# A change to a kernel

A Trainium2 kernel in raw Bass. Each change is traced through the code before it is run; then its result is given, and at the end why.

## The inputs

From the reference program:

~~~python
D_MODEL = 1024
BATCH = 1
SEQ = 128
DEPTH = 2
DEC_BATCH = 1
DEC_SEQ = 256
PAST_LEN = 128
GRID_W = 64
N_EVEN = (DEPTH + 1) // 2
N_ODD = DEPTH // 2
EPS = 1e-6
GN_EPS = 64e-5
ROPE_BASE = 10000.0
Q_BLOCK = 128
H_A = 4
DK_A = 64
DV_A = 128
ALPHA_RANK = 16
GATE_NORM = 16.0
CHUNK = 64
H_B = 8
N_B = 64
W_LORA = 64
A_LORA = 64
G_LORA = 128
H_C = 8
Q_RANK = 256
KV_RANK = 128
NOPE_C = 64
ROPE_C = 32
DV_C = 64
H_D = 4
DH_D = 64
DV_D = 128
N_EXPERTS = 16
N_GROUPS = 4
EXPERTS_PER_GROUP = N_EXPERTS // N_GROUPS
TOP_K = 2
D_FF_EXPERT = 512
MIX_WIDTH = H_A * DV_A + H_B * N_B
EVEN_SPLITS = (H_A * DK_A, H_A * DK_A, H_A * DV_A, H_A * DV_A, 2 * ALPHA_RANK,
               H_B * N_B, H_B * N_B, H_B * N_B, 2 * W_LORA, 2 * A_LORA, G_LORA)
ODD_SPLITS = (Q_RANK, KV_RANK, ROPE_C, H_D * 2 * DH_D, H_D * 2 * DH_D, H_D * DV_D)
EVEN_COLS = sum(EVEN_SPLITS)
ODD_COLS = sum(ODD_SPLITS)
kernel_name = 'hybrid_diffusion_prefix_trunk_step'
~~~

The reference program's inputs, by name, type and shape:

~~~text
x_prompt: float32 [1, 128, 1024]
x_sample: float32 [1, 256, 1024]
state_gla: float32 [1, 1, 2, 4, 64, 128]
state_rwkv: float32 [1, 1, 2, 8, 64, 64]
cache_mla_ckv: float32 [1, 1, 128, 128]
cache_mla_krope: float32 [1, 1, 128, 32]
cache_diff_k: float32 [1, 1, 4, 2, 128, 64]
cache_diff_v: float32 [1, 1, 4, 128, 128]
c: float32 [1, 1024]
c_ctx: float32 [1024]
norm_g: float32 [2, 2, 1024]
w_mod: float32 [2, 1024, 6144]
b_mod: float32 [2, 6144]
ev_w_in: float32 [1, 1024, 3488]
gla_a_up: float32 [1, 2, 16, 256]
gla_a_b: float32 [1, 2, 256]
gla_o_g: float32 [1, 128]
rw_w0: float32 [1, 2, 512]
rw_w2: float32 [1, 2, 64, 512]
rw_a0: float32 [1, 2, 512]
rw_a2: float32 [1, 2, 64, 512]
rw_g2: float32 [1, 128, 512]
rw_kk: float32 [1, 512]
rw_ka: float32 [1, 512]
rw_rk: float32 [1, 8, 64]
rw_gn_g: float32 [1, 512]
rw_gn_b: float32 [1, 512]
ev_w_out: float32 [1, 1024, 1024]
od_w_in: float32 [1, 1024, 1952]
mla_qa_g: float32 [1, 256]
mla_q_up: float32 [1, 256, 768]
mla_kva_g: float32 [1, 128]
mla_kv_up: float32 [1, 128, 1024]
mla_qn_g: float32 [1, 96]
mla_kn_g: float32 [1, 96]
diff_qn_g: float32 [1, 64]
diff_kn_g: float32 [1, 64]
diff_lam: float32 [1, 4, 64]
diff_subln_g: float32 [1, 128]
od_w_out: float32 [1, 1024, 1024]
moe_w_router: float32 [1024, 16]
moe_b_router: float32 [16]
moe_w_gate: float32 [2, 16, 1024, 512]
moe_w_up: float32 [2, 16, 1024, 512]
moe_w_down: float32 [2, 16, 512, 1024]
~~~

## The kernel

This version passes the check below. Parts that the changes do not touch are left out, as marked.

~~~python
import math
from contextlib import ExitStack
import concourse.bass as bass
from concourse import mybir
F32 = mybir.dt.float32
I32 = mybir.dt.int32
ALU = mybir.AluOpType
ACT = mybir.ActivationFunctionType
AX = mybir.AxisListType
P = 128
D = 1024
KD = D // P
TILES = 3
NTOK = TILES * P
# ... lines 15 to 17 left out
NE = 16
# ... lines 19 to 21 left out
CHUNK = KD * 512
EWL, EAA, EGL, EAL, EKB, ER, EQ, EK_, EVB, EV, EG, EVEN = 0, 128, 256, 384, 416, 928, 1440, 1696, 1952, 2464, 2976, 3488
# ... lines 24 to 37 left out
GRP = 32
SETS = 3
CAP = SETS * GRP
# ... lines 41 to 45 left out
YS = 768
FULL = 6
SMALL = 2 * GRP
XROW = FULL * CAP + (NE - FULL) * SMALL
NX = 9
ROWS = XROW + NX * CAP
# ... lines 52 to 69 left out
def bc(ap, axis, n):
    a = ap.unsqueeze(axis)
    shape = list(a.shape)
    shape[axis] = n
    return a.broadcast_to(shape)
def build(nc, io, known):
    seen = {}
    count = {"pe": 0, "act": 0, "dve": 0, "pool": 0}
    with ExitStack() as ctx:
        def sb(name, cols, rows=P):
            return ctx.enter_context(nc.sbuf_tensor(name, [rows, cols], F32))
        sems = {}
        def sem(name):
            if name not in sems:
                sems[name] = ctx.enter_context(nc.semaphore(name))
            return sems[name]
        for e in count:
            sem(e)
        def tick(engine, *name):
            count[engine] += 1
            if name:
                seen[name] = (engine, count[engine])
            return sem(engine), 1
        def when(*name):
            engine, value = known.get(name, ("pe", 1)) if known is not None else ("pe", 1)
            if known and name not in known:
                raise KeyError(name)
            return sem(engine), value
# ... lines 98 to 105 left out
        PB = ctx.enter_context(nc.psum_tensor("PB", [P, 8, 512], F32))
# ... lines 107 to 109 left out
        hT = sb("hT", KD * NTOK)
# ... lines 111 to 113 left out
        mulA = sb("mulA", 4 * KD * 2)
        scT = sb("scT", KD * 32)
        small = sb("small", 256)
        brout = sb("brout", 16)
        wrout = sb("wrout", KD * NE)
        gatek = sb("gatek", 2 * TILES)
        rows_i = ctx.enter_context(nc.sbuf_tensor("rows_i", [P, 2 * TILES], I32))
        xtab = ctx.enter_context(nc.sbuf_tensor("xtab", [P, 32], I32))
        Xd = nc.dram_tensor("dispatched", (ROWS, D), F32, kind="Internal").ap()
        Yd = nc.dram_tensor("expert_out", (ROWS, D), F32, kind="Internal").ap()
# ... lines 124 to 128 left out
        xv = x[:, :].rearrange("p (t d) -> p t d", t=TILES)
# ... lines 130 to 132 left out
        gatev = gate[:, :].rearrange("p (c s d) -> p c s d", c=2, s=2)
        mrow = gate[:, 0:D].rearrange("p (b n) -> p b n", b=2)
        scTv = scT[:, :].rearrange("p (k c) -> p k c", c=32)
        zeros = gate[:, D:2 * D]
# ... lines 137 to 141 left out
            def take(words):
                a = pos[0]
                pos[0] += words
                assert pos[0] <= arena_words, pos[0]
                return arena[:, a:a + words]
            return take
        take = carve(0)
        E = take(2 * EVEN).rearrange("p (t n) -> p t n", t=2)
# ... lines 150 to 177 left out
        def place(h):
# ... lines 179 to 192 left out
        take = carve(0)
# ... lines 194 to 223 left out
        take = carve(0)
        slots_x = take(3 * CHUNK)
        xb = take(2 * D).rearrange("p (b d) -> p b d", b=2)
# ... lines 227 to 229 left out
        hidT = take(2 * KF * CAP).rearrange("p (b n) -> p b n", b=2)
        yb = take(2 * YS).rearrange("p (b d) -> p b d", b=2)
# ... lines 232 to 241 stand in the diff
        PLACE = [(5, 0, 4), (2, 3, 1)]
        PLACE0 = (0, 1, 4)
        LOADS = (8, 9, 8, 8, 8, 7)
        def M(name):
            a, w = _M[name]
            return cmoe[:, a:a + w]
        def R(rows, name, lo=0, n=None):
# ... lines 249 to 254 left out
        mods_gap = [(1, 1), (1, 2), (1, 3)]
# ... lines 256 to 283 left out
        def steps_of(L, step, i, c):
            v = L["base"] + c + 1 + EARLY
            return L["S"][step], (v if i is None else i * L["k"] + v)
# ... lines 287 to 289 left out
        def stores_of(L, sems, base, i, c):
            v = base + 48 * (c // L["k"] + 1)
            return sems, (v if i is None else i * 48 + v)
        half = NE // 2
        w_place = [sem(f"expert_w_landed{s}") for s in range(6)]
        blk = steps("blk")
        x_land = [sem(f"x_landed{b}") for b in range(2)]
        y_st = [sem(f"y_stored{b}") for b in range(2)]
        base_loop, extra_loop = [], []
        for l in range(2):
# ... lines 300 to 309 stand in the diff
        def _(sp):
            owner = [None] * SLOTS
            def load(kind, src, name):
                s = where[name]
                if owner[s] is not None:
                    sp.wait_ge(*when(*owner[s]))
# ... lines 316 to 320 left out
            def weights(l, m, e, place, landed):
                sp.dma_start(wplace[place], io["w_moe"][l][m][bass.ds(e, 1)].rearrange("e p n -> (e p) n")).then_inc(landed, 16)
            def early(l, m, e, place):
                weights(l, m, e, place, w_place[place])
            def gate_w(L, l, i, c, b, e):
                sp.wait_ge(*steps_of(L, "ga", i, c - 2))
                weights(l, 0, e, PLACE[b][0], w_place[PLACE[b][0]])
            def up_w(L, l, i, c, b, e):
                sp.wait_ge(*steps_of(L, "gu", i, c - 2))
                weights(l, 1, e, PLACE[b][1], w_place[PLACE[b][1]])
            def down_w(L, l, i, c, b, e):
                sp.wait_ge(*steps_of(L, "dn", i, c - 2))
                weights(l, 2, e, PLACE[b][2], w_place[PLACE[b][2]])
            def expert(at):
                return nc.sync.value_load(xtab[0:1, at], min_val=0, max_val=NE - 1)
            def experts(l):
# ... lines 337 to 358 left out
                sp.wait_ge(*when("rows", l))
                e3, e4 = expert(slice(3, 4)), expert(slice(4, 5))
                sp.wait_ge(*steps_of(L, "ga", None, 0))
                early(l, 1, 2, 0)
                sp.wait_ge(*steps_of(L, "gu", None, 0))
                early(l, 2, 1, 1)
                gate_w(L, l, None, 3, 1, e3)
# ... lines 366 to 400 stand in the diff
                    load(*item)
            load(*stream[0])
            for t in range(TILES):
                sp.dma_start(xv[:, t, :], io["x"][t]).then_inc(sem("ld_x"), 16)
            load(*stream[1])
            sp.dma_start(cst[:, :], io["consts"]).then_inc(sem("ld_const"), 16)
# ... lines 407 to 413 stand in the diff
            for t in range(TILES):
                sp.wait_ge(*when("x_moe", 1, t))
                sp.dma_start(io["y"][t], xv[:, t, :]).then_inc(sem("st_y"), 16)
            sp.wait_ge(sem("st_y"), TILES * 16)
        @block.gpsimd
        def _(pool):
# ... lines 420 to 472 left out
            def prep(g, n, a, name, i):
                pool.wait_ge(*when(name, g, n))
                k = tok[n % 2]
                rows = kkn[:, i, :] if a == 0 else E[:, i, ER:ER + 512]
# ... lines 477 to 508 left out
            def experts(l):
# ... lines 510 to 521 left out
                pool.wait_ge(*steps_of(L, "xT_p", None, 1))
                pool.dma_start(xb[0:CAP, 1, :], Xd[3 * CAP:4 * CAP, :]).then_inc(x_land[1], 16)
                with pool.Fori(2, FULL // 2) as i:
                    for b in range(2):
                        pool.wait_ge(*steps_of(L, "xT_p", i, b - 2))
                        pool.dma_start(xb[0:CAP, b, :], Xd[bass.ds(i * 2 * CAP + b * CAP, CAP), :]).then_inc(x_land[b], 16)
                with pool.Fori(FULL // 2, half) as i:
                    for b in range(2):
# ... lines 530 to 540 stand in the diff
            meet(pool, "pool", "moe0")
            dma(rowsO, io["rows_odd"].partition_broadcast(P), "ld_odd")
# ... lines 543 to 561 left out
        def _(pe):
            reader = [None] * 8
# ... lines 564 to 567 left out
            def mm(out, lhsT, rhs, start=True, stop=True, **k):
                return nc.tensor.matmul(out, lhsT, rhs, start=start, stop=stop, **k)
            def tp(out, in_, n=P):
                return nc.tensor.transpose(out, in_, ident[0:n, 0:n])
# ... lines 572 to 574 left out
            def mod_rows(l, n, h, bank):
                w = slot[where[("modr", l, n)]]
                if h == 0:
                    chunk_landed("modr", l, n)
                    claim(bank, "mrow", l, n)
                for j in range(4):
                    ins = mm(PB[32 * j:32 * j + 32, bank, :], scTv[:, 4 * h + j, :], w[:, 4 * h + j, :], h == 0, h == 1)
                if h == 1:
                    ins.then_inc(*tick("pe", "modr", l, n))
            def mod_columns(l, n, bank, b, at=0):
                pe.wait_ge(*when("mrow", l, n))
                if at == 0:
                    claim(bank, "modT", l, n)
                reader[bank] = ("modT", l, n)
                for j in range(4):
                    ins = mm(PB[:, bank, at + 2 * j:at + 2 * j + 2], mrow[:, b, 128 * j:128 * j + 128], C("fold"))
                ins.then_inc(*tick("pe", "modp", l, n))
# ... lines 592 to 878 left out
            def solve(g, n):
# ... lines 880 to 901 left out
                for h in range(8):
                    both(lambda c, r: mm(PB[r, 0, 64 * h:64 * h + 64], k[r, 1, 64 * h:64 * h + 64], ident[r, r], h == 0, False,
                                         skip_group_check=True))
# ... lines 905 to 913 left out
                for q in range(2):
                    pe.wait_ge(*when("U", g, n, q))
                    for h in range(4 * q, 4 * q + 4):
                        both(lambda c, r: mm(PB[64 - 64 * c:128 - 64 * c, 2, 64 * h:64 * h + 64], k[r, 2, 64 * h:64 * h + 64],
                                             UU[r, place(h), :], False, False, skip_group_check=True))
                        both(lambda c, r: mm(PB[r, 3, 64 * h:64 * h + 64], masked(h, 0, 1)[r, :], UU[r, place(h), :], False, False,
                                             skip_group_check=True))
            def chain(g, n, step):
# ... lines 922 to 930 left out
                for h in range(8):
                    new = mm(PB[64 - 64 * c:128 - 64 * c, 2, 64 * h:64 * h + 64], MT[r, h, :], state[r, h, :], False, h == 7,
                             skip_group_check=True)
# ... lines 934 to 973 left out
            def rows_pick(L, l, c):
                pe.wait_ge(*when("hot", l, c))
                pe.wait_ge(*when("htok", l, TILES - 1))
                pe.wait_ge(*steps_of(L, "xT_v", None, c - 1))
                pe.wait_ge(*steps_of(L, "xT_a", None, c - 1))
                for k in range(KD):
                    for t in range(TILES):
# ... lines 981 to 993 stand in the diff
                n = lo.stop - lo.start
                for s, r in enumerate(rows):
                    mm(PB[GRP * s:GRP * s + GRP, bank, 0:n], r, w[:, lo], start, stop)
# ... lines 997 to 1002 left out
            def gate_up(L, i, c, b, cap, places=None):
# ... lines 1004 to 1019 left out
            def hidden_T(L, i, c, b, cap, ahead):
# ... lines 1021 to 1032 left out
            def down(L, i, c, b, cap):
                pe.wait_ge(*steps_of(L, "hT_v", i, c))
                pe.wait_ge(*steps_of(L, "y_a", i, c - 1))
                pe.wait_ge(*steps_of(L, "y_v", i, c - 1))
                pe.wait_ge(*loads_of(L, L["land"][b][2], L["land_base"][b][2], i, c))
                w = wplace[PLACE[b][2]].rearrange("p (k n) -> p k n", k=KF)
                for h in range(2):
                    lo, hi = (slice(FS * h, FS * h + FS), slice(YS + 128 * h, YS + 128 * h + 128)) if cap == CAP else \
                        (slice(256 * h, 256 * h + 256), slice(512 + 256 * h, 768 + 256 * h))
                    for k in range(KF):
# ... lines 1043 to 1048 stand in the diff
                    for b in banks:
                        if reader[b] is not None:
                            pe.wait_ge(*when(*reader[b]))
                        reader[b] = None
                def pair(i, caps, at=0):
                    for n in (1, 2):
                        c = at + n
                        if i is None and c == 1:
                            down(L, i, 0, 0, CAP)
                            pe.wait_ge(*steps_of(L, "hT_v", i, 0))
# ... lines 1059 to 1070 left out
                hidden_T(L, None, 0, 0, CAP, 1)
                gate_up(L, None, 1, 1, CAP)
                pair(None, lambda n: CAP)
# ... lines 1074 to 1102 stand in the diff
                    claim(4 + t % 2, "cqT", t)
                    for k in range(2):
                        tp(PB[:, 4 + t % 2, 128 * k:128 * k + 128], O[:, t, OCQ + 128 * k:OCQ + 128 * k + 128])
# ... lines 1106 to 1109 left out
                tp(PB[:, 5, 0:128], cckv).then_inc(*tick("pe", "cT", 3))
# ... lines 1111 to 1312 left out
        def _(act):
# ... lines 1314 to 1316 left out
            def fn(out, in_, f, *name, **k):
                step(nc.scalar.activation(out, in_, f, **k), *name)
# ... lines 1319 to 1333 left out
            def square(l, s, t, *ready):
                act.wait_ge(*when(*ready))
                fn(sqb, xv[:, t, :], ACT.Square, "sq", l, s, t, accum_out=small[:, t:t + 1])
                act.wait_ge(*when("var", "norm", l, s, t))
                fn(small[:, t:t + 1], small[:, t:t + 1], ACT.Sqrt, "root", "norm", l, s, t)
# ... lines 1339 to 1349 left out
            def modulated(l, s, tiles=range(TILES)):
                for t in tiles:
                    act.wait_ge(*when("xnT", l, s, t, 1))
                    cond = 0 if t == 0 else 1
                    for k in range(4, 8):
                        fn(hTv[:, k, t * P:(t + 1) * P], PB[:, 7, 128 * (k - 4):128 * (k - 4) + 128], ACT.Identity,
                           *(("hT", l, s, t, 1) if k == 7 else ()), scale=mulAv[:, l, s, k, cond:cond + 1],
                           bias=modTv[:, l, 24 * s + k, cond:cond + 1])
# ... lines 1358 to 1441 left out
            def mod_row(l, n, bank, b):
                act.wait_ge(*when("modr", l, n))
                fn(mrow[:, b, :], PB[:, bank, :], ACT.Copy, "mrow", l, n)
# ... lines 1445 to 1541 left out
            def rows_copy(L, i, c, b):
                act.wait_ge(*steps_of(L, "xT_p", i, c))
                act.wait_ge(*steps_of(L, "gu", i, c - L["k"]))
                nc.scalar.activation(xT[:, b, 0:4 * CAP], PB[:, 0, 0:4 * CAP], ACT.Copy).then_inc(L["S"]["xT_a"], 1)
            def silu(L, i, c, b, cap):
                act.wait_ge(*steps_of(L, "ga", i, c))
                act.wait_ge(*steps_of(L, "hid", i, c - L["k"]))
                n = FS if cap == CAP else FF // 2
# ... lines 1550 to 1556 stand in the diff
                act.wait_ge(*steps_of(L, "y_v", i, c))
                act.dma_start(Yd[row, 0:2 * n], yb[0:cap, b, 0:2 * n]).then_inc(L["stores"][0][b], 16)
                for h in range(2):
                    if cap == SMALL:
                        act.dma_start(Yd[row, 512 + 256 * h:768 + 256 * h], yb[SMALL:P, b, 256 * h:256 * h + 256])\
                            .then_inc(L["stores"][0][b], 16)
# ... lines 1563 to 1566 left out
            def experts(l):
# ... lines 1568 to 1573 left out
                with act.Fori(0, FULL // 2 - 1) as i:
                    for n in (1, 2):
                        rows_copy(L, i, n + 1, (n + 1) % 2)
                        store(L, i, n - 1, (n - 1) % 2, bass.ds(i * 2 * CAP + (n - 1) * CAP, CAP), CAP)
                        silu(L, i, n + 1, (n + 1) % 2, CAP)
                for c in (FULL - 1, FULL):
# ... lines 1580 to 1611 stand in the diff
            squares(0, 0)
            for n in range(EARLY_MODS):
                mod_row(0, n, n % 2, n % 2)
            act.wait_ge(*when("mulA", 0, 0))
            modulated(0, 0, (0,))
            for g, tiles in enumerate(((0,), (1, 2))):
# ... lines 1618 to 1650 left out
                if g == 0:
                    act.wait_ge(*when("zeros"))
# ... lines 1653 to 1655 left out
                for n in range(len(units[g])):
                    turns(g, n)
                    if n and first[n - 1]:
                        chain_out(g, n - 1)
# ... lines 1660 to 1666 stand in the diff
            act.wait_ge(*when("even", 1, 1))
            fn(tmpE[1], PB[:, 4, :], ACT.Copy, "gmc", 1, 0)
# ... lines 1669 to 1671 left out
            for l in range(2):
                if l == 1:
# ... lines 1674 to 1685 left out
                    for u in range(16, 48):
# ... lines 1687 to 1698 left out
                        scale = (96 if m < 8 else 64) ** -0.5
# ... lines 1700 to 1715 left out
                for t in range(TILES):
                    for b in range(2):
                        act.wait_ge(*when("htok_p", l, t, b))
                        fn(htok[:, t, 512 * b:512 * b + 512], PB[:, 2 * t + b, :], ACT.Copy, "htok_c", l, t, b)
# ... lines 1720 to 1736 stand in the diff
            def step(ins, *name):
                ins.then_inc(*tick("dve", *name))
                dve.wait_ge(sem("dve"), count["dve"])
            def tt(out, a, b, op, *name):
                step(V.tensor_tensor(out, a, b, op), *name)
            def ts(out, a, s1, s2, op0, op1, *name):
                step(V.tensor_scalar(out, a, s1, s2, op0, op1) if op1 is not None else
                     V.tensor_scalar(out, a, s1, None, op0), *name)
            def stt(out, a, s, b, op0, op1, *name):
                step(V.scalar_tensor_tensor(out=out, in0=a, scalar=s, in1=b, op0=op0, op1=op1), *name)
            def cp(out, a, *name):
                step(V.tensor_copy(out, a), *name)
            def red(out, a, *name, op=ALU.add):
                step(V.tensor_reduce(out, a, AX.X, op), *name)
# ... lines 1751 to 1755 left out
            def mod_chunk(l, n, bank, at=0):
                dve.wait_ge(*when("modp", l, n))
                tt(modTv[:, l, 4 * n:4 * n + 4, :], PB[:, bank, at:at + 8].rearrange("p (j c) -> p j c", c=2),
                   bc(cols[:, COL_BM + 48 * l + 4 * n:COL_BM + 48 * l + 4 * n + 4], 2, 2), ALU.add, "modT", l, n)
                for s in range(2):
                    if n == 6 * s + 3:
                        ng = bc(cols[:, COL_NG + 8 * (2 * l + s):COL_NG + 8 * (2 * l + s) + 8], 2, 2)
                        stt(mulAv[:, l, s, :, :], modTv[:, l, 24 * s + 8:24 * s + 16, :], 1.0, ng, ALU.add, ALU.mult,
                            "mulA", l, s)
# ... lines 1765 to 1790 left out
            def modulated(l, s, tiles=range(TILES)):
                for t in tiles:
                    cond = 0 if t == 0 else 1
                    dve.wait_ge(*when("xnT", l, s, t, 0))
                    for k in range(4):
                        ts(hTv[:, k, t * P:(t + 1) * P], PB[:, 6, 128 * k:128 * k + 128],
                           mulAv[:, l, s, k, cond:cond + 1], modTv[:, l, 24 * s + k, cond:cond + 1],
                           ALU.mult, ALU.add, *(("hT", l, s, t, 0) if k == 3 else ()))
# ... lines 1799 to 2009 left out
            def route(l):
                at = [0]
# ... lines 2012 to 2018 stand in the diff
                c1 = big[:, 0:192]
                v4 = lambda a: a.rearrange("p (g e) -> p g e", e=4)
                v44 = lambda a: a.rearrange("p (g e j) -> p g e j", e=4, j=4)
                v16 = lambda a: a.rearrange("p (t e) -> p t e", e=16)
# ... lines 2023 to 2045 left out
                tt(v16(gw), v16(gw), bc(rec[:, 0:TILES], 2, 16), ALU.mult)
# ... lines 2047 to 2057 stand in the diff
                ts(f0, rank, 0.5, None, ALU.is_lt, None)
                tt(f0, f0, mask, ALU.mult)
# ... lines 2060 to 2094 left out
                cp(xtab[:, 31:32], cum[:, 15:16])
                tt(big16, bc(rk, 1, 16), bc(M("pos"), 2, 16), ALU.is_equal)
# ... lines 2097 to 2102 stand in the diff
                V.tensor_copy(xT[:, b, 4 * CAP:8 * CAP], PB[:, 1, 0:4 * CAP]).then_inc(L["S"]["xT_v"], 1)
            def hidden(L, i, c, b, cap):
                dve.wait_ge(*steps_of(L, "silu", i, c))
                dve.wait_ge(*steps_of(L, "gu", i, c))
                dve.wait_ge(*steps_of(L, "hT_p", i, c - L["k"]))
                n = FS if cap == CAP else FF // 2
                V.tensor_tensor(hid[:, b, 0:n], sil[:, b, 0:n], PB[:, 4 + b, 0:n], ALU.mult).then_inc(L["S"]["hid"], 1)
            def hidden_copy(L, i, c, b, cap):
# ... lines 2111 to 2119 stand in the diff
                L = base_loop[l]
                hidden(L, None, 0, 0, CAP)
# ... lines 2122 to 2130 left out
                for c in (FULL - 1, FULL):
                    rows_copy(L, None, c + 1, (c + 1) % 2)
# ... lines 2133 to 2168 stand in the diff
                cos = bc(C("cos" + kind, w * (t - 1), w), 1, nh)
                sin = C("sin" + kind, w * (t - 1), w).rearrange("p (a b q) -> p a b q", a=2, b=2)
# ... lines 2171 to 2436 left out
            for l in range(2):
# ... lines 2438 to 2446 left out
                for t in range(TILES):
                    combine(l, t)
                    if t == 2:
# ... lines 2450 to 2459 stand in the diff
    a, b = np.arange(P)[:, None], np.arange(P)[None, :]
    same = (a // CH) == (b // CH)
# ... lines 2462 to 2493 left out
    for kind, dim in (("c", 32), ("d", 64)):
        half = dim // 2
# ... lines 2496 to 2570 left out
~~~

## The check

Each version is built for the chip and then run in the instruction-level simulator with its race detector on. The run must end, and the outputs must be finite and agree with the reference within bounds. A version can fail by a data race, a semaphore race, a deadlock, NaN or inf, wrong values, a read of memory that it has not written, or a refusal by the build. The simulator fills memory that was never written with NaN and refuses most reads of bytes that still belong to an earlier tile.

## Change 1, to the kernel above

~~~diff
--- before.py
+++ after.py
@@ -232,10 +232,14 @@
         cmoe = take(NMOE)
         route_w = take(1920)
         mask = small[:, 176:224]
-        yg = slots_x[:, 0:6 * D].rearrange("p (c d) -> p c d", c=6)
         htok = take(TILES * D).rearrange("p (t d) -> p t d", t=TILES)
         hot = take(2 * TILES * CAP).rearrange("p (e t n) -> p e t n", e=2, t=TILES)
-        hots = [hot[:, 0, :, :], hot[:, 1, :, :], route_w[:, 1600:1600 + TILES * CAP].rearrange("p (t n) -> p t n", t=TILES)]
+        hots = [hot[:, 0, :, :], hot[:, 1, :, :], None]
+        spread = take(3 * NTOK).rearrange("p (c n) -> p c n", c=3)
+        hots[2] = spread[:, 0, 0:TILES * CAP].rearrange("p (t n) -> p t n", t=TILES)
+        slotsT = [route_w[:, a:a + NTOK].rearrange("p (t n) -> p t n", t=TILES) for a in (300, 684, 1536)]
+        yg = [hT[:, :].rearrange("p (t d) -> p t d", t=TILES), htok]
+        LAST = NE - 3
         RING_OF = {5: 0, 0: 1, 2: 2}
         wplace = [ring[:, RING_OF[s] * CHUNK:(RING_OF[s] + 1) * CHUNK] if s in RING_OF else
                   slots_x[:, (1, 3, 4).index(s) * CHUNK:((1, 3, 4).index(s) + 1) * CHUNK] for s in range(6)]
@@ -300,10 +304,11 @@
             lead = {(0, 0): -16, (1, 2): 16}
             bases = [[16 * LOADS[PLACE[b][m]] * l + lead.get((b, m), 0) for m in range(3)] for b in range(2)]
             base_loop.append(loop(blk, l * NE, 2, [[w_place[s] for s in PLACE[b]] for b in range(2)], bases,
-                                  (x_land, [16 * ((half - 2) * l - 2), 16 * ((half - 1) * l - 1)]), (y_st, 48 * half * l + 48)))
+                                  (x_land, [16 * ((half - 2) * l - 2), 16 * ((half - 1) * l - 1)]),
+                                  (y_st, [48 * (half - 1) * l + 48, 48 * (half - 2) * l + 48])))
             ext = [sem(f"ext{l}_w_landed{m}") for m in range(3)]
             extra_loop.append(loop(steps(f"ext{l}"), 0, 1, [ext], [[0] * 3],
-                                   ([sem(f"ext{l}_x_landed")], [0]), ([sem(f"ext{l}_y_stored")], 48)))
+                                   ([sem(f"ext{l}_x_landed")], [0]), ([sem(f"ext{l}_y_stored")], [48])))
         units = [[(0, 0), (0, 1)], [(0, 0), (1, 1), (1, 0), (0, 1)]]
         block = ctx.enter_context(nc.Block())
         @block.sync
@@ -366,35 +371,40 @@
                 up_w(L, l, None, 3, 1, e3)
                 down_w(L, l, None, 2, 0, 2)
                 gate_w(L, l, None, 4, 0, e4)
-                with sp.Fori(1, half - 2) as i:
+                with sp.Fori(1, half - 3) as i:
                     es = [expert(bass.ds(i * 2 + n, 1)) for n in (1, 2, 3, 4)]
                     for n in range(2):
                         up_w(L, l, i, 2 + n, n, es[n + 1])
                         down_w(L, l, i, 1 + n, 1 - n, es[n])
                         gate_w(L, l, i, 3 + n, 1 - n, es[n + 2])
-                e13, e14, e15 = [expert(slice(n, n + 1)) for n in range(NE - 3, NE)]
+                e11, e12, e13, e14, e15 = [expert(slice(n, n + 1)) for n in range(NE - 5, NE)]
+                n_extra = nc.sync.value_load(xtab[0:1, 31:32], min_val=0, max_val=NX)
+                up_w(L, l, None, NE - 4, 0, e12)
+                down_w(L, l, None, NE - 5, 1, e11)
+                gate_w(L, l, None, NE - 3, 1, e13)
+                up_w(L, l, None, NE - 3, 1, e13)
+                down_w(L, l, None, NE - 4, 0, e12)
+                with sp.If(n_extra > 0):
+                    X = extra_loop[l]
+                    sp.wait_ge(*steps_of(L, "gu", None, NE - 4))
+                    sp.wait_ge(*steps_of(L, "dn", None, NE - 4))
+                    with sp.Fori(0, NX) as i:
+                        e = nc.sync.value_load(xtab[0:1, bass.ds(i + NE, 1)], min_val=0, max_val=NE - 1)
+                        for m in range(3):
+                            sp.wait_ge(*steps_of(X, ("ga", "gu", "dn")[m], i, -1))
+                            weights(l, m, e, PLACE[0][m], X["land"][0][m])
+                        sp.wait_ge(*steps_of(X, "xT_p", i, -1))
+                        sp.dma_start(htok[0:CAP, 0, :], Xd[bass.ds(i * CAP + XROW, CAP), :]).then_inc(X["rows"][0][0], 16)
+                    sp.wait_ge(*steps_of(X, "gu", None, NX - 1))
+                    sp.wait_ge(*steps_of(X, "dn", None, NX - 1))
+                gate_w(L, l, None, NE - 2, 0, e14)
                 up_w(L, l, None, NE - 2, 0, e14)
                 down_w(L, l, None, NE - 3, 1, e13)
                 gate_w(L, l, None, NE - 1, 1, e15)
                 up_w(L, l, None, NE - 1, 1, e15)
                 down_w(L, l, None, NE - 2, 0, e14)
                 down_w(L, l, None, NE - 1, 1, e15)
-                n_extra = nc.sync.value_load(xtab[0:1, 31:32], min_val=0, max_val=NX)
-                with sp.If(n_extra > 0):
-                    X = extra_loop[l]
-                    sp.wait_ge(*steps_of(L, "gu", None, NE - 1))
-                    sp.wait_ge(*steps_of(L, "dn", None, NE - 1))
-                    with sp.Fori(0, NX) as i:
-                        e = nc.sync.value_load(xtab[0:1, bass.ds(i + NE, 1)], min_val=0, max_val=NE - 1)
-                        for m in range(3):
-                            sp.wait_ge(*steps_of(X, ("ga", "gu", "dn")[m], i, -1))
-                            weights(l, m, e, PLACE[0][m], X["land"][0][m])
-                        sp.wait_ge(*steps_of(X, "xT_p", i, -1))
-                        sp.dma_start(xb[0:CAP, 0, :], Xd[bass.ds(i * CAP + XROW, CAP), :]).then_inc(X["rows"][0][0], 16)
-                    sp.wait_ge(*steps_of(X, "gu", None, NX - 1))
-                    sp.wait_ge(*steps_of(X, "dn", None, NX - 1))
                 if l:
-                    sp.wait_ge(*when("y_all", l))
                     return
                 for n, item in enumerate(stream[first:first + len(mods_gap)]):
                     sp.wait_ge(*steps_of(L, ("ga", "gu", "ga")[n], None, NE - (2, 2, 1)[n]))
@@ -407,7 +417,6 @@
             for item in stream[2:first]:
                 load(*item)
             experts(0)
-            sp.wait_ge(sem(f"combined{TILES - 1}"), 32)
             for item in stream[first + len(mods_gap):]:
                 load(*item)
             experts(1)
@@ -530,11 +539,13 @@
                         pool.wait_ge(*steps_of(L, "xT_p", i, b - 2))
                         pool.dma_start(xb[0:SMALL, b, :], Xd[bass.ds(i * 2 * SMALL + b * SMALL + FULL * GRP, SMALL), :])\
                             .then_inc(x_land[b], 16)
-                pool.wait_ge(*when("y_all", l))
+                pool.wait_ge(*when("extra_done", l))
+                for c in (LAST - 2, LAST - 1):
+                    pool.wait_ge(*stores_of(L, y_st[c % 2], L["stores"][1][c % 2], None, c))
                 for t in range(TILES):
                     for ch in range(2):
                         pool.indirect_dma_start(
-                            yg[:, 3 * ch + t, :], None, Yd,
+                            yg[ch][:, t, :], None, Yd,
                             bass.IndirectOffsetOnAxis(ap=rows_i[:, 3 * ch + t:3 * ch + t + 1], axis=0))\
                             .then_inc(sem(f"combined{t}"), 16)
             experts(0)
@@ -981,13 +992,13 @@
                         ins = mm(PB[:, k // 4, CAP * (k % 4):CAP * (k % 4) + CAP], htok[:, t, 128 * k:128 * k + 128],
                                  hots[c][:, t, :], t == 0, t == TILES - 1)
                 ins.then_inc(L["S"]["xT_p"], 1)
-            def rows_T(L, i, c, b):
+            def rows_T(L, i, c, b, rows=None):
                 pe.wait_ge(*loads_of(L, L["rows"][0][b], L["rows"][1][b], i, c))
                 pe.wait_ge(*steps_of(L, "xT_v", i, c - 1))
                 pe.wait_ge(*steps_of(L, "xT_a", i, c - 1))
                 pe.wait_ge(*steps_of(L, "hT_v", i, c - L["k"]))
                 for k in range(KD):
-                    ins = tp(PB[:, k // 4, CAP * (k % 4):CAP * (k % 4) + CAP], xb[0:CAP, b, 128 * k:128 * k + 128], CAP)
+                    ins = tp(PB[:, k // 4, CAP * (k % 4):CAP * (k % 4) + CAP], (rows or xb[0:CAP, b, :])[:, 128 * k:128 * k + 128], CAP)
                 ins.then_inc(L["S"]["xT_p"], 1)
             def strips(bank, stat, cap, w, lo, hi, start, stop):
                 rows = [stat[:, GRP * s:GRP * s + GRP] for s in range(cap // GRP)]
@@ -1043,6 +1054,23 @@
                         at = cap * k if cap == CAP else 128 * (k % 2) + 64 * (k // 2)
                         ins = strips(6 + h, hidT[:, b, at:at + cap], cap, w[:, k, :], lo, hi, k == 0, k == KF - 1)
                 ins.then_inc(L["S"]["dn"], 1)
+            def spread_T(l):
+                pe.wait_ge(*when("slotsT", l))
+                for n, bank in enumerate((1, 2, 4)):
+                    for t in range(TILES):
+                        ins = tp(PB[:, bank, 128 * t:128 * t + 128], slotsT[n][:, t, :])
+                    ins.then_inc(*tick("pe", "spreadT", l, n))
+            def combine(L, l, c):
+                n, b = c - LAST, c % 2
+                pe.wait_ge(*when("tokens_of", l, n))
+                pe.wait_ge(*steps_of(L, "y_a", None, c))
+                pe.wait_ge(*steps_of(L, "y_v", None, c))
+                for t in range(TILES):
+                    for h in range(2):
+                        r = slice(64 * h, 64 * h + 64)
+                        ins = mm(PB[:, 2 * t + h, :], spread[r, n, 128 * t:128 * t + 128], yb[r, b, 0:512], n == 0, n == 2,
+                                 skip_group_check=True)
+                    ins.then_inc(*tick("pe", "combine", l, n, t))
             def experts(l):
                 L = base_loop[l]
                 def banks_free(*banks):
@@ -1074,29 +1102,47 @@
                 with pe.Fori(1, FULL // 2 - 1) as i:
                     pair(i, lambda n: CAP)
                 pair(None, lambda n: CAP if n < 2 else SMALL, FULL - 2)
-                with pe.Fori(FULL // 2, half - 1) as i:
+                with pe.Fori(FULL // 2, half - 2) as i:
                     pair(i, lambda n: SMALL)
-                down(L, None, NE - 2, 0, SMALL)
-                hidden_T(L, None, NE - 1, 1, SMALL, 0)
-                down(L, None, NE - 1, 1, SMALL)
                 n_extra = nc.tensor.value_load(xtab[0:1, 31:32], min_val=0, max_val=NX)
+                down(L, None, LAST - 1, 0, SMALL)
                 with pe.If(n_extra > 0):
                     X = extra_loop[l]
-                    for step in ("hT_v", "y_a", "y_v"):
-                        pe.wait_ge(*steps_of(L, step, None, NE - 1))
+                    for step in ("y_a", "y_v"):
+                        pe.wait_ge(*steps_of(L, step, None, LAST - 1))
                     with pe.Fori(0, NX) as i:
-                        rows_T(X, i, 0, 0)
+                        rows_T(X, i, 0, 0, htok[0:CAP, 0, :])
                         gate_up(X, i, 0, 0, CAP)
                         hidden_T(X, i, 0, 0, CAP, 0)
                         down(X, i, 0, 0, CAP)
+                    for step in ("y_a", "y_v"):
+                        pe.wait_ge(*steps_of(X, step, None, NX - 1))
+                rows_T(L, None, LAST + 1, 0)
+                hidden_T(L, None, LAST, 1, SMALL, 1)
+                gate_up(L, None, LAST + 1, 0, SMALL)
+                rows_T(L, None, LAST + 2, 1)
+                down(L, None, LAST, 1, SMALL)
+                hidden_T(L, None, LAST + 1, 0, SMALL, 1)
+                pe.wait_ge(*steps_of(L, "xT_v", None, LAST + 2))
+                spread_T(l)
+                gate_up(L, None, LAST + 2, 1, SMALL)
+                hidden_T(L, None, LAST + 2, 1, SMALL, 0)
+                pe.wait_ge(*steps_of(L, "hT_v", None, LAST + 2))
+                for n in range(3):
+                    pe.wait_ge(*when("tokens_of", l, n))
+                combine(L, l, LAST)
+                down(L, None, LAST + 1, 0, SMALL)
+                combine(L, l, LAST + 1)
+                down(L, None, LAST + 2, 1, SMALL)
+                combine(L, l, LAST + 2)
+                for t in range(TILES):
+                    for h in range(2):
+                        reader[2 * t + h] = ("sum", l, t)
                 if l == 0:
-                    for m, ln in enumerate(mods_gap + [None]):
-                        if ln:
-                            for h in range(2):
-                                mod_rows(*ln, h, 2 + m % 2)
-                        if m:
-                            mod_columns(*mods_gap[m - 1], 4 + (m - 1) % 2, (m - 1) % 2)
-                pe.wait_ge(*when("y_all", l))
+                    for m, ln in enumerate(mods_gap):
+                        for h in range(2):
+                            mod_rows(*ln, h, 6 + m % 2)
+                        mod_columns(*ln, 6 + m % 2, m % 2)
             def latents_T():
                 for t in range(TILES):
                     pe.wait_ge(*when("ocn", t))
@@ -1550,7 +1596,7 @@
                 nc.scalar.activation(sil[:, b, 0:n], PB[:, 2 + b, 0:n], ACT.Silu).then_inc(L["S"]["silu"], 1)
             def store(L, i, c, b, row, cap):
                 act.wait_ge(*steps_of(L, "dn", i, c))
-                act.wait_ge(*stores_of(L, L["stores"][0][b], L["stores"][1], i, c - L["k"]))
+                act.wait_ge(*stores_of(L, L["stores"][0][b], L["stores"][1][b], i, c - L["k"]))
                 n = FS if cap == CAP else 256
                 nc.scalar.activation(yb[:, b, 0:n], PB[:, 6, 0:n], ACT.Copy).then_inc(L["S"]["y_a"], 1)
                 act.wait_ge(*steps_of(L, "y_a", i, c))
@@ -1580,32 +1626,45 @@
                     rows_copy(L, None, c + 1, (c + 1) % 2)
                     store(L, None, c - 1, (c - 1) % 2, slice((c - 1) * CAP, c * CAP), CAP)
                     silu(L, None, c + 1, (c + 1) % 2, SMALL)
-                with act.Fori(FULL // 2, half - 1) as i:
+                with act.Fori(FULL // 2, half - 2) as i:
                     for n in (1, 2):
                         rows_copy(L, i, n + 1, (n + 1) % 2)
                         store(L, i, n - 1, (n - 1) % 2, bass.ds(i * 2 * SMALL + (n - 1) * SMALL + FULL * GRP, SMALL), SMALL)
                         silu(L, i, n + 1, (n + 1) % 2, SMALL)
-                for n in (NE - 2, NE - 1):
-                    store(L, None, n, n % 2, slice(n * SMALL + FULL * GRP, (n + 1) * SMALL + FULL * GRP), SMALL)
                 n_extra = nc.scalar.value_load(xtab[0:1, 31:32], min_val=0, max_val=NX)
+                store(L, None, LAST - 1, 0, slice((LAST - 1) * SMALL + FULL * GRP, LAST * SMALL + FULL * GRP), SMALL)
                 with act.If(n_extra > 0):
                     X = extra_loop[l]
-                    for b in range(2):
-                        act.wait_ge(*stores_of(L, y_st[b], L["stores"][1], None, NE - 2 + b))
+                    act.wait_ge(*stores_of(L, y_st[0], L["stores"][1][0], None, LAST - 1))
                     with act.Fori(0, NX) as i:
                         rows_copy(X, i, 0, 0)
                         silu(X, i, 0, 0, CAP)
                         store(X, i, 0, 0, bass.ds(i * CAP + XROW, CAP), CAP)
-                    act.wait_ge(*stores_of(X, X["stores"][0][0], X["stores"][1], None, NX - 1))
-                for b in range(2):
-                    act.wait_ge(*stores_of(L, y_st[b], L["stores"][1], None, NE - 2 + b))
-                fn(small[:, 254:255], small[:, 75:76], ACT.Copy, "y_all", l)
-                if l == 0:
-                    for m, ln in enumerate(mods_gap):
-                        mod_row(*ln, 2 + m % 2, m % 2)
+                    act.wait_ge(*stores_of(X, X["stores"][0][0], X["stores"][1][0], None, NX - 1))
+                fn(small[:, 254:255], small[:, 75:76], ACT.Copy, "extra_done", l)
+                rows_copy(L, None, LAST + 1, 0)
+                silu(L, None, LAST + 1, 0, SMALL)
+                rows_copy(L, None, LAST + 2, 1)
+                y_copy(L, l, LAST)
+                for n, bank in ((0, 1), (2, 4)):
+                    act.wait_ge(*when("spreadT", l, n))
+                    fn(spread[:, n, :], PB[:, bank, 0:NTOK], ACT.Copy, "tokens_of", l, n)
+                silu(L, None, LAST + 2, 1, SMALL)
+                for t in range(TILES):
+                    chosen(l, t)
+                y_copy(L, l, LAST + 1)
+                y_copy(L, l, LAST + 2)
+            def y_copy(L, l, c):
+                b = c % 2
+                act.wait_ge(*steps_of(L, "dn", None, c))
+                if c == LAST + 2:
+                    act.wait_ge(*when("combine", l, 0, TILES - 1))
+                else:
+                    act.wait_ge(*stores_of(L, y_st[b], L["stores"][1][b], None, c - 2))
+                nc.scalar.activation(yb[:, b, 0:256], PB[:, 6, 0:256], ACT.Copy).then_inc(L["S"]["y_a"], 1)
             def chosen(l, t):
                 act.wait_ge(sem(f"combined{t}"), 32 * (l + 1))
-                fn(yg[:, t, :], yg[:, t, :], ACT.Copy, "chosen0", l, t, scale=gatek[:, t:t + 1])
+                fn(yg[0][:, t, :], yg[0][:, t, :], ACT.Copy, "chosen0", l, t, scale=gatek[:, t:t + 1])
             act.wait_ge(sem("ld_cols"), 16)
             act.wait_ge(*when("scT0"))
             fn(scTv[:, :, 0:2], cols[:, COL_C:COL_C + 16].rearrange("p (k c) -> p k c", c=2), ACT.Silu, "scT")
@@ -1660,7 +1719,7 @@
                     levels(g, n, n + 1 == len(units[g]))
                     solve(g, n, first)
                     if g == 0 and n == 0:
-                        act.dma_start(Yd[XROW:ROWS, :].rearrange("(b p) d -> p b d", p=CAP), bc(zeros[0:CAP, :], 1, NX))\
+                        act.dma_start(Yd[XROW - 2 * CAP:ROWS, :].rearrange("(b p) d -> p b d", p=CAP), bc(zeros[0:CAP, :], 1, NX + 2))\
                             .then_inc(sem("xd_zero"), 16)
                 end("act", f"units{g}")
             act.wait_ge(*when("gm", 1, 0))
@@ -1720,17 +1779,18 @@
                     seen[("htok", l, t)] = ("act", count["act"])
                 gate_rows(l, 1)
                 experts(l)
-                chosen(l, 0)
-                chosen(l, 1)
                 if l == 0:
                     square(1, 0, 0, "x_moe", 0, 0)
-                chosen(l, 2)
+                    mod_row(*mods_gap[0], 6, 0)
+                    square(1, 0, 1, "x_moe", 0, 1)
+                    mod_row(*mods_gap[1], 7, 1)
+                    mod_row(*mods_gap[2], 6, 0)
                 end("act", f"moe{l}")
                 if l == 0:
+                    act.wait_ge(*when("mulA", 1, 0))
                     modulated(1, 0, (0,))
-                    for t in (1, 2):
-                        square(1, 0, t, "x_moe", 0, t)
-                        modulated(1, 0, (t,))
+                    square(1, 0, 2, "x_moe", 0, 2)
+                    modulated(1, 0, (1, 2))
         @block.vector
         def _(dve):
             V = nc.vector
@@ -2012,7 +2072,7 @@
                 def w(n):
                     at[0] += n
                     return route_w[:, at[0] - n:at[0]]
-                sel, c2, gsc, grank, big, picked = w(48), w(192), w(12), w(48), w(768), w(9)
+                sel, c2, gsc, grank, big, picked = w(48), w(192), w(12), w(48), w(768), w(48)
                 rank, f0, f1, gw, row, ge = w(48), w(48), w(48), w(48), w(48), w(48)
                 cum, xbk, off, ov, rec = w(16), w(16), w(16), w(16), w(4)
                 key, rk, base, cap = w(16), w(16), w(16), w(16)
@@ -2047,11 +2107,13 @@
                 dve.wait_ge(sem("ld_cmoe"), 16 * (l + 1))
                 dve.wait_ge(*when("places", l))
                 place = v16(PB[:, 3, 0:48])
-                stt(picked.rearrange("p (t e) -> p t e", e=3), place[:, :, 0:3], 1.0, v16(mask)[:, :, 0:3], ALU.add, ALU.mult)
-                for e in range(3):
+                stt(v16(picked), place, 1.0, v16(mask), ALU.add, ALU.mult)
+                def hots_of(e):
                     for t in range(TILES):
-                        ts(hots[e][:, t, :], M("slots"), picked[:, 3 * t + e:3 * t + e + 1], None, ALU.is_equal, None,
+                        ts(hots[e][:, t, :], M("slots"), picked[:, 16 * t + e:16 * t + e + 1], None, ALU.is_equal, None,
                            *(("hot", l, e) if t == TILES - 1 else ()))
+                hots_of(0)
+                hots_of(1)
                 tri = M("tri16").rearrange("p (e j) -> p e j", e=16)
                 tt(big.rearrange("p (t e j) -> p t e j", t=TILES, e=16), bc(v16(mask), 2, 16), bc(tri, 1, TILES), ALU.mult)
                 red(rank, big.rearrange("p (g j) -> p g j", j=16))
@@ -2097,6 +2159,17 @@
                 tt(big16, big16, bc(M("pos"), 1, 16), ALU.mult)
                 red(off, big16)
                 cp(xtab[:, 0:NE], off, "rows", l)
+                hots_of(2)
+                for n in range(3):
+                    ts(key, rk, float(LAST + n), None, ALU.is_equal, None)
+                    tt(v16(c2[:, 0:48]), v16(picked), bc(key, 1, TILES), ALU.mult)
+                    red(c2[:, 48:51], v16(c2[:, 0:48]))
+                    tt(v16(c2[:, 0:48]), v16(gw), bc(key, 1, TILES), ALU.mult)
+                    red(c2[:, 51:54], v16(c2[:, 0:48]))
+                    for t in range(TILES):
+                        ts(slotsT[n][:, t, :].rearrange("p (a n) -> p a n", a=2), bc(M("slots")[:, 0:SMALL], 1, 2),
+                           c2[:, 48 + t:49 + t], c2[:, 51 + t:52 + t], ALU.is_equal, ALU.mult,
+                           *(("slotsT", l) if (n, t) == (2, TILES - 1) else ()))
             def rows_copy(L, i, c, b):
                 dve.wait_ge(*steps_of(L, "xT_p", i, c))
                 dve.wait_ge(*steps_of(L, "gu", i, c - L["k"]))
@@ -2111,9 +2184,12 @@
                 dve.wait_ge(*steps_of(L, "hT_p", i, c))
                 dve.wait_ge(*steps_of(L, "dn", i, c - L["k"]))
                 V.tensor_copy(hidT[:, b, 0:KF * cap], PB[:, 0, 0:KF * cap]).then_inc(L["S"]["hT_v"], 1)
-            def out_copy(L, i, c, b, cap):
+            def out_copy(L, i, c, b, cap, l=None):
                 dve.wait_ge(*steps_of(L, "dn", i, c))
-                dve.wait_ge(*stores_of(L, L["stores"][0][b], L["stores"][1], i, c - L["k"]))
+                if l is None:
+                    dve.wait_ge(*stores_of(L, L["stores"][0][b], L["stores"][1][b], i, c - L["k"]))
+                else:
+                    dve.wait_ge(*when("combine", l, 0, TILES - 1))
                 n = FS if cap == CAP else 256
                 V.tensor_copy(yb[:, b, n:2 * n], PB[:, 7, 0:n]).then_inc(L["S"]["y_v"], 1)
             def experts(l):
@@ -2133,36 +2209,52 @@
                     out_copy(L, None, c - 1, (c - 1) % 2, CAP)
                     hidden_copy(L, None, c, c % 2, CAP if c < FULL else SMALL)
                     hidden(L, None, c + 1, (c + 1) % 2, SMALL)
-                with dve.Fori(FULL // 2, half - 1) as i:
+                with dve.Fori(FULL // 2, half - 2) as i:
                     for n in (1, 2):
                         rows_copy(L, i, n + 1, (n + 1) % 2)
                         out_copy(L, i, n - 1, (n - 1) % 2, SMALL)
                         hidden_copy(L, i, n, n % 2, SMALL)
                         hidden(L, i, n + 1, (n + 1) % 2, SMALL)
-                out_copy(L, None, NE - 2, 0, SMALL)
-                hidden_copy(L, None, NE - 1, 1, SMALL)
-                out_copy(L, None, NE - 1, 1, SMALL)
                 n_extra = nc.vector.value_load(xtab[0:1, 31:32], min_val=0, max_val=NX)
+                out_copy(L, None, LAST - 1, 0, SMALL)
                 with dve.If(n_extra > 0):
                     X = extra_loop[l]
-                    for b in range(2):
-                        dve.wait_ge(*stores_of(L, y_st[b], L["stores"][1], None, NE - 2 + b))
+                    dve.wait_ge(*stores_of(L, y_st[0], L["stores"][1][0], None, LAST - 1))
                     with dve.Fori(0, NX) as i:
                         rows_copy(X, i, 0, 0)
                         hidden(X, i, 0, 0, CAP)
                         hidden_copy(X, i, 0, 0, CAP)
                         out_copy(X, i, 0, 0, CAP)
-                if l == 0:
-                    for m, ln in enumerate(mods_gap):
-                        mod_chunk(*ln, 4 + m % 2)
-            def combine(l, t):
+                    dve.wait_ge(*stores_of(X, X["stores"][0][0], X["stores"][1][0], None, NX - 1))
+                rows_copy(L, None, LAST + 1, 0)
+                hidden_copy(L, None, LAST, 1, SMALL)
+                hidden(L, None, LAST + 1, 0, SMALL)
+                rows_copy(L, None, LAST + 2, 1)
+                out_copy(L, None, LAST, 1, SMALL)
+                hidden_copy(L, None, LAST + 1, 0, SMALL)
+                dve.wait_ge(*when("spreadT", l, 1))
+                cp(spread[:, 1, :], PB[:, 2, 0:NTOK], "tokens_of", l, 1)
+                hidden(L, None, LAST + 2, 1, SMALL)
+                hidden_copy(L, None, LAST + 2, 1, SMALL)
+                combine_rows(l, 0)
+                combine_rows(l, 1)
+                out_copy(L, None, LAST + 1, 0, SMALL)
+                combine_rows(l, 2)
+                out_copy(L, None, LAST + 2, 1, SMALL, l)
+            def combine_rows(l, t):
                 dve.wait_ge(*when("chosen0", l, t))
                 dve.wait_ge(sem(f"combined{t}"), 32 * (l + 1))
                 dve.wait_ge(*when("gate", l, 1, 3))
-                y0, y1 = yg[:, t, :], yg[:, 3 + t, :]
-                stt(y0, y1, gatek[:, 3 + t:4 + t], y0, ALU.mult, ALU.add)
-                tt(y0, y0, gatev[:, 0 if t == 0 else 1, 1, :], ALU.mult)
-                tt(xv[:, t, :], xv[:, t, :], y0, ALU.add, "x_moe", l, t)
+                y0, y1 = yg[0][:, t, :], yg[1][:, t, :]
+                stt(y1, y1, gatek[:, 3 + t:4 + t], y0, ALU.mult, ALU.add)
+                tt(y1, y1, gatev[:, 0 if t == 0 else 1, 1, :], ALU.mult)
+                tt(xv[:, t, :], xv[:, t, :], y1, ALU.add)
+            def combine(l, t):
+                y1 = yg[1][:, t, :]
+                dve.wait_ge(*when("combine", l, 2, t))
+                tt(y1, PB[:, 2 * t:2 * t + 2, :].rearrange("p b n -> p (b n)"), gatev[:, 0 if t == 0 else 1, 1, :], ALU.mult,
+                   "sum", l, t)
+                tt(xv[:, t, :], xv[:, t, :], y1, ALU.add, "x_moe", l, t)
             def rope(v, t, kind, nh, tmp):
                 w = 32 if kind == "c" else 64
                 q = w // 4
@@ -2450,10 +2542,13 @@
                         end("dve", f"moe{l}")
                     if l == 0:
                         if t:
-                            modulated(1, 0, (t - 1,))
+                            mod_chunk(*mods_gap[t - 1], 5 + t)
+                        if t == 2:
+                            mod_chunk(*mods_gap[2], 6)
+                            modulated(1, 0, (0,))
                         norm_rows(1, 0, t, t)
                 if l == 0:
-                    modulated(1, 0, (2,))
+                    modulated(1, 0, (1, 2))
     return seen
 def constants():
     import numpy as np
~~~

### Trace

1. Hunks in order.
   - Arena: `hots[2]` moves to a new `spread` (3*384 words). `slotsT` views `route_w` at 300, 684 and 1536. `yg` becomes hT plus htok. `LAST` = 13.
   - Store bases become one per buffer.
   - sync: loop to `half - 3`, extras moved before gate 14, extra rows loaded to htok, waits on `y_all` and `combined2` removed.
   - gpsimd: gathers wait for `extra_done` and stores 11 and 12.
   - tensor: `rows_T` operand, `spread_T` (banks 1, 2, 4), `combine` (banks 0-5), new tail, mods in banks 6/7.
   - scalar: `y_copy`, Yd zero fill widened, squares and mod rows reordered.
   - vector: `picked` 48 wide, `hots_of(2)` late, slotsT, `combine_rows`, `combine`, mod chunks moved.

2. Views in `route_w`. The allocations run 48, 240, 252, 300, then big to 1068, picked to 1116, six 48s to 1404, 68 words to 1472, and key, rk, base, cap to 1536. `slotsT[0]` and `[1]` are exactly big (300-1068); `[2]` is 1536-1920, the end of `take(1920)`. Does the new loop overwrite its own inputs? It reads picked, gw, key, rk and c2[0:54], all outside. The last printed use of big is `red(off, big16)`, before it.

3. Arena growth is 1152 words, 4608 bytes per partition. The limit and some takes are left out, so no total can be formed.

4. Store counts. Stored experts are 0..12: buffer 0 has seven, buffer 1 has six, each 48. Layer 1 bases are 48*7+48 and 48*6+48, matching `half - 1` and `half - 2`. The gather waits for c=11 (48*6 above base) and c=12 (48*7), exactly the final values. `store`, `out_copy` and both extra sections use the indexed base. Closed.

5. Weight loads. The old trip i=5 gave up12, down11, gate13, up13, down12, gate14; the unrolled lines give the same with extras before gate14. Extras overwrite places 5, 0, 4 after `gu` 12 and `dn` 12, the last uses of those buffer-0 weights. Expert 13 has 2 and 3 already, and its down weight goes to place 1 after dn 11. Gate14 follows the extra `gu` and `dn` of trip 8. Each place is still loaded the same number of times.

6. Extras on the engines. The tensor queue has done gate_up(13) in banks 3 and 5 and down(12) in 6 and 7. Extras use 0, 1, 2, 4, 6, 7. Bank 0 is free because `down` waits for hT_v 12; banks 2 and 4 because hidden_T(12) followed hidden(12); banks 6 and 7 by the `y_a`/`y_v` waits at `LAST - 1`. Extra rows land in htok, so gpsimd may fill xb[0] with expert 14 meanwhile. The htok load follows gu 12, which follows every `rows_pick`. yb[0] is guarded on scalar and vector by the store-12 wait, then by the last extra store. After the loop the tensor engine waits for extra y_a and y_v. Closed.

7. Does gathering into hT and htok meet readers? `extra_done` follows the last extra store, hence its row transposes from htok. The hT transposes precede `htok_c`, earlier on scalar. Later writes to hT by scalar `modulated` wait for xnT, downstream of norm_rows, which comes after all three `combine_rows` on vector. Closed.

8. Rows of experts 13..15 are never stored, yet gathers may name them. They are 13*64+192 = 1024 to XROW = 1216, and the fill starts at XROW-192 = 1024. (192+864)/96 = 11 = NX+2. Layer 1 stores stop at 1024 too, so zeros survive. Overflow slots past 64 match nothing in slotsT and still come from extra rows. No token is counted twice.

9. Mathematics of `combine`. A transposed slotsT has slot on partitions, duplicated at 0-63 and 64-127, holding the gate weight. Small `down` puts columns 0-511 in partitions 0-63 and 512-1023 in 64-127; the store lines state the same map. Thus `yb[r, b, 0:512]` with h gives bank 2t+h its half. `rk` is the position of each expert, as the off reduction shows, so key picks position LAST+n. Masked picked values are 0; `hots` used the same one-based comparison.

10. Can an unused slot bring NaN, since 0 times NaN counts now? xb comes from Xd for 64 rows, including unused ones. The printed fill covers Yd only. Its semaphore is called `xd_zero`, and lines just after `act.wait_ge(*when("zeros"))` are left out; whether Xd is filled there is not printed. The name points to such a fill. Open risk, not shown.

11. PSUM of `combine`. Bank 1: spread_T waits for xT_v 15. Banks 2 and 4: hidden_T(14) follows hidden(14). Then gate_up(15) uses 3 and 5. Before combine(13) come hT_v 15 and all three `tokens_of`, so banks 0-5 are free. Only downs in 6 and 7 sit between the combines, so groups n=0,1,2 keep their bits. The PSUM page of the Trainium skill forbids different row tiles in one bank at once: h=0 uses even banks and h=1 odd banks throughout. Scalar and vector read spreadT after the tick for that bank. Vector reads banks 2t, 2t+1 after the n=2 tick for t, while the tensor engine writes other banks.

12. yb reuse. y_copy(13) waits for store 11, y_copy(14) for store 12. y_copy(15) and the last out_copy wait for `combine` (l,0,2), the read of yb[1] for 13. y_a and y_v still total 16 per layer. Cycle question: scalar runs `chosen` before y_copy(14); it needs the gathers, which need extra_done and stores only. Closed.

13. Modulation tail. Banks 6/7 are free through combine(15)'s y waits. Chunks m=0,1,2 are in 6, 7, 6; vector reads 5+1=6, 5+2=7, 6. mulA(1,0) is produced by chunk (1,3), and scalar now waits for it. mrow half 0 is rewritten only after modr of the third chunk, issued after mod_columns of the first.

14. Cycle question: gap2's mod_row follows square(1,0,1), which needs var of tile 1 from norm_rows(1,0,1,1), after mod_chunk(gap0). That chunk needs only square 0. The transposes of tile 0 into 6/7 presumably claim modT of gap2, which vector does at t=2. If norm_rows of tile 1 needed those transposes finished, there would be a cycle or an overwrite. Its body is left out; modulated(0) stands before norm_rows(…,2,2), consistent with two row buffers. Not shown either way.

15. `rows or xb[...]` relies on an access pattern being true; that is unknown builder behaviour. Pointer scalars are [P,1] and each vector instruction has one PSUM tensor input. The transposes in `spread_T` are 128 by 128. The tensor engine's removed `y_all` wait is replaced by `sum` readers on banks 0-5 and by step waits on 6/7.

16. Weighing: no printed line fails. Open are the Xd fill (step 10), row buffers (step 14) and arena space. The riskiest new access is combine reading yb while y_copy(15) refills it; `act.wait_ge(*when("combine", l, 0, TILES - 1))` closes it. The forecast is a pass.

Verdict before the run: it passes the check (chance of passing: 73 in 100).

### Result

The version passed the check. It also gave the right result on a Trainium2 chip.

## Why change 1 passed

A near version failed with a data race:

~~~text
RaceCondition: Single-core race (core 0)
READ(mulA) without proper synchronization with prior op WRITE(mulA) which is DVE instruction #684, but this READ is only synchronized with DVE instructions through #683.
Prior Instruction I-15536 : DVE TensorScalarPtr wait:S[dve]>=580 out=[dt.float32@mulA_set+32:[[64, 128], [1, 16]]] in=[dt.float32@modT_set+112:[[192, 128], [1, 16]], 1, dt.float32@cols_set+32:[[144, 128], [1, 8], [0, 2]]] op0=AluOpType.add reverse0=False op1=AluOpType.mult reverse1=False apply_transpose=False is_tensor_scalar_addr=False is_scalar_tensor_tensor=True is_tensor_tensor_scan=False negate_second_output=False  update:S[dve]++1
[cut]
~~~

From that version to this one:

~~~diff
--- before.py
+++ after.py
@@ -1788,4 +1788,5 @@
                 end("act", f"moe{l}")
                 if l == 0:
+                    act.wait_ge(*when("mulA", 1, 0))
                     modulated(1, 0, (0,))
                     square(1, 0, 2, "x_moe", 0, 2)
~~~

The easiest place to break is the scalar engine's `modulated(1, 0, (0,))`, which reads `mulAv` as its scale. Before the change, vector ran `mod_chunk(*ln, 4 + m % 2)` inside `experts(0)`, ahead of every `combine` and of every `norm_rows(1, 0, t, t)`. The `xnT` wait in `modulated` therefore carried the earlier write of `mulA` with it. Now the last chunk, `mod_chunk(*mods_gap[2], 6)`, runs at t = 2, after tile 0 has been normalised.

That chunk ticks twice: `tt` ends as "modT", then `stt` ends as "mulA". The near version's message names exactly this pair. The write is DVE #684, with `out` in mulA and `modT` as input, and the read is ordered only through #683. A likely path for #683 is the claim of the transpose bank, whose reader `mod_columns` sets to ("modT", l, n); the transpose code is left out. The `bias` from `modTv` is covered, but the `scale` is one tick short.

The only line that differs, `act.wait_ge(*when("mulA", 1, 0))`, waits for that second tick. Later scalar reads follow it in the queue. Vector's own reads follow the `dve.wait_ge(sem("dve"), count["dve"])` in `step`. The rule comes from the code and the message: a semaphore wait orders only up to the value it names, together with what the incrementing engine had itself waited for.

The trace in hindsight. The forecast was right. Step 13 decided the real risk: "mulA(1,0) is produced by chunk (1,3), and scalar now waits for it". It did not say that `xnT` alone reaches only the modT tick, and step 16 chose the refill of yb as the riskiest access instead. Steps 10 and 14 rested on left-out lines, step 15 on unknown builder behaviour, and step 3 left the space total open. The pass and the chip result settle these for the tested inputs: no NaN from unused rows, no cycle around `norm_rows`, `rows or xb[...]` accepted, and the arena fits.

To carry over. When a producer moves later in its engine's order, list each reader on another engine that was covered only by a wait on something later; check that the remaining wait reaches the last tick of the producer, here "mulA" and not the "modT" just before it.
